# Loading and transposing the norm gain and the AdaLN shift and scale biases at the start of the layer

A Trainium2 kernel in Tile, reviewed for correctness before it was run.

## The reference

~~~python
import jax, jax.numpy as jnp
from jax import lax
import numpy as np
D_MODEL = 2048
BATCH = 1
SEQ = 256
DEPTH = 1
N_MIXERS = 2
EXPAND = 2
BRANCH_WIDTH = EXPAND * D_MODEL
SC_WIDTH = 3
LRU_CONV_WIDTH = 4
LRU_HEAD_DIM = 256
LRU_HEADS = BRANCH_WIDTH // LRU_HEAD_DIM
RGLRU_C = 8.0
N_CONV_LAYERS = (DEPTH + 1) // N_MIXERS
N_LRU_LAYERS = DEPTH // N_MIXERS
EPS = 1e-6
kernel_name = "hybrid_shortconv_rglru_adaln"
def rmsnorm(x, g):
    xf = x.astype(jnp.float32)
    y = xf * lax.rsqrt(jnp.mean(xf * xf, axis=-1, keepdims=True) + EPS)
    return (y * g.astype(jnp.float32)).astype(x.dtype)
def adaln(h, c, w, b):
    mod = jnp.einsum('bd,df->bf', jax.nn.silu(c), w) + b
    shift, scale, gate = jnp.split(mod, 3, axis=-1)
    h = h * (1.0 + scale[:, None, :]) + shift[:, None, :]
    return h, gate
def causal_depthwise_conv(u, w):
    width, e = w.shape
    rhs = w[:, None, :].astype(u.dtype)
    return lax.conv_general_dilated(
        u, rhs, window_strides=(1,), padding=[(width - 1, 0)],
        dimension_numbers=('NWC', 'WIO', 'NWC'), feature_group_count=e)
def short_conv_mixer(h, w_in, conv_w, w_out):
    proj = jnp.einsum('bsd,de->bse', h, w_in)
    b_gate, c_gate, v, g = jnp.split(proj, 4, axis=-1)
    u = causal_depthwise_conv(c_gate * v, conv_w)
    y = b_gate * u * jax.nn.silu(g)
    return jnp.einsum('bse,ed->bsd', y, w_out)
def _linear_recurrence_combine(left, right):
    a_l, b_l = left
    a_r, b_r = right
    return a_l * a_r, a_r * b_l + b_r
def rglru_mixer(h, w_in, conv_w, conv_b, w_a, b_a, w_x, b_x, lam, w_out):
    proj = jnp.einsum('bsd,de->bse', h, w_in)
    v, g = jnp.split(proj, 2, axis=-1)
    v = causal_depthwise_conv(v, conv_w) + conv_b
    bsz, seq, e = v.shape
    n_heads, head_dim = w_a.shape[0], w_a.shape[1]
    vh = v.reshape(bsz, seq, n_heads, head_dim)
    r = jax.nn.sigmoid(jnp.einsum('bshi,hij->bshj', vh, w_a) + b_a).reshape(bsz, seq, e)
    i = jax.nn.sigmoid(jnp.einsum('bshi,hij->bshj', vh, w_x) + b_x).reshape(bsz, seq, e)
    log_a = -RGLRU_C * r.astype(jnp.float32) * jax.nn.softplus(-lam.astype(jnp.float32))
    a = jnp.exp(log_a)
    norm_mult = jnp.sqrt(-jnp.expm1(2.0 * log_a))
    b = norm_mult * (i * v).astype(jnp.float32)
    _, hs = lax.associative_scan(_linear_recurrence_combine, (a, b), axis=1)
    y = hs.astype(h.dtype) * jax.nn.silu(g)
    return jnp.einsum('bse,ed->bsd', y, w_out)
def setup_inputs(seed: int = 0) -> dict:
    key = jax.random.key(seed)
    ks = jax.random.split(key, 24)
    D, E, H, Dh = D_MODEL, BRANCH_WIDTH, LRU_HEADS, LRU_HEAD_DIM
    nA, nB = N_CONV_LAYERS, N_LRU_LAYERS
    f32 = jnp.float32
    n = lambda k, shape, s: jax.random.normal(k, shape, f32) * s
    x = jax.random.normal(ks[0], (BATCH, SEQ, D), f32)
    c = jax.random.normal(ks[1], (BATCH, D), f32)
    norm_g = 1.0 + n(ks[2], (DEPTH, D), 0.02)
    ada_w = n(ks[3], (DEPTH, D, 3 * D), 0.5 * D ** -0.5)
    ada_b = n(ks[4], (DEPTH, 3 * D), 0.02)
    sc_w_in = n(ks[5], (nA, D, 4 * E), D ** -0.5)
    sc_conv_w = n(ks[6], (nA, SC_WIDTH, E), SC_WIDTH ** -0.5)
    sc_w_out = n(ks[7], (nA, E, D), E ** -0.5)
    lru_w_in = n(ks[8], (nB, D, 2 * E), D ** -0.5)
    lru_conv_w = n(ks[9], (nB, LRU_CONV_WIDTH, E), LRU_CONV_WIDTH ** -0.5)
    lru_conv_b = n(ks[10], (nB, E), 0.02)
    lru_w_a = n(ks[11], (nB, H, Dh, Dh), Dh ** -0.5)
    lru_b_a = n(ks[12], (nB, H, Dh), 0.02)
    lru_w_x = n(ks[13], (nB, H, Dh, Dh), Dh ** -0.5)
    lru_b_x = n(ks[14], (nB, H, Dh), 0.02)
    a_pow_c = jax.random.uniform(ks[15], (nB, E), f32, minval=0.9, maxval=0.999)
    a0 = a_pow_c ** (1.0 / RGLRU_C)
    lru_lambda = jnp.log(a0) - jnp.log1p(-a0)
    lru_w_out = n(ks[16], (nB, E, D), E ** -0.5)
    final_g = 1.0 + n(ks[17], (D,), 0.02)
    return {
        "x": x, "c": c, "norm_g": norm_g, "ada_w": ada_w, "ada_b": ada_b,
        "sc_w_in": sc_w_in, "sc_conv_w": sc_conv_w, "sc_w_out": sc_w_out,
        "lru_w_in": lru_w_in, "lru_conv_w": lru_conv_w, "lru_conv_b": lru_conv_b,
        "lru_w_a": lru_w_a, "lru_b_a": lru_b_a, "lru_w_x": lru_w_x, "lru_b_x": lru_b_x,
        "lru_lambda": lru_lambda, "lru_w_out": lru_w_out, "final_g": final_g,
    }
def reference(x, c, norm_g, ada_w, ada_b, sc_w_in, sc_conv_w, sc_w_out,
              lru_w_in, lru_conv_w, lru_conv_b, lru_w_a, lru_b_a, lru_w_x, lru_b_x,
              lru_lambda, lru_w_out, final_g):
    for layer in range(DEPTH):
        j = layer // N_MIXERS
        h = rmsnorm(x, norm_g[layer])
        h, gate = adaln(h, c, ada_w[layer], ada_b[layer])
        if layer % N_MIXERS == 0:
            y = short_conv_mixer(h, sc_w_in[j], sc_conv_w[j], sc_w_out[j])
        else:
            y = rglru_mixer(h, lru_w_in[j], lru_conv_w[j], lru_conv_b[j],
                            lru_w_a[j], lru_b_a[j], lru_w_x[j], lru_b_x[j],
                            lru_lambda[j], lru_w_out[j])
        x = x + gate[:, None, :] * y
    return rmsnorm(x, final_g)
_drawn_inputs = setup_inputs
def setup_inputs(seed=0):
    import zlib
    import numpy as np
    out = dict(_drawn_inputs(seed))
    spreads = {}
    factors = {'norm_g': 5.944, 'ada_b': 2.767, 'final_g': 2.829}
    for name, (base, spread) in spreads.items():
        noise = np.random.default_rng([zlib.crc32(name.encode()), seed]).standard_normal(out[name].shape)
        drawn = base * np.exp(spread * noise) if base else spread * noise
        out[name] = __import__('jax').numpy.asarray(drawn.astype(out[name].dtype))
    for name, factor in factors.items():
        out[name] = (out[name] * factor).astype(out[name].dtype)
    return out
~~~

## The kernel before

This version passed the check below.

~~~python
from contextlib import ExitStack, contextmanager
import concourse.bass as bass
import concourse.tile as tile
from concourse import mybir
from concourse._compat import with_exitstack
from concourse.masks import make_identity
F32 = mybir.dt.float32
F32R = mybir.dt.float32r
AF = mybir.ActivationFunctionType
ALU = mybir.AluOpType
P = 128
D = 2048
E = 4096
T = 256
KT = D // P
NCT = E // P
TT = T // P
EPS = 1e-6
CT = 4
NCH = 4
NS = CT * NCH
ADA = [2] * 8
QUARTERS = (1, 2, 3, 0)
SLOT = 2048
ASLOT = 1024
NSLOT = KT // CT + 4 * NCH
LOAD = 0.19
ALOAD = 1.55
PRODUCTS = 0.343
VBLOCK = 0.143
VPIECE = 1.5
VSUM = 1.22
SBLOCK = 0.119
SCOPY = 1.03
SSEED = 2.05
WLAG = 6.0
ALAG = 9.0
WAHEAD = 14.0
AAHEAD = 6.0
RAW0 = 22.9
FIRST = 24.0
ISSUE_US = 2.0
EARLY_US = 2.0
CONV_AT = 44
LOAD_US = 2.65
PIECE_US = 1.47
PRODUCT_US = 0.1133
HI_US = 1.9
LO_US = 2.28
SUM_US = 1.5
STALL_US = 0.4
AHEAD_US = 3.0
ADD_US = 1.22
COPY_US = 1.03
TURN_US = 0.5
PE_TURNS = (2, 4)
TOTAL_US = 2.95
FOLD_US = 0.75
FEATURE_US = 0.5
SHARE = 1.5
PACE = (0, 0, 0, 1, 3, 2, 2, 2, 2, 1)
def plan():
    steps, ready = [], [0.0] * ADA[0]
    done = {}
    pieces = [(sum(ADA[:g]), nk, i) for g, nk in enumerate(ADA) if g for i in range(4 * nk)]
    load, pe, dve, act = 0.0, 4.0, 0.0, 0.0
    burst = SLOT // P
    credit = 0.0
    def ada():
        nonlocal load, dve
        piece = pieces.pop(0)
        load = max(load, dve - AAHEAD) + ALOAD
        dve = max(dve, load + 2.0) + VPIECE
        if piece[2] == 4 * piece[1] - 1:
            ready.extend([dve + ALAG] * piece[1])
        return piece
    def products(n, need):
        nonlocal load, pe, dve, act, credit
        between = []
        load = max(load, pe - WAHEAD)
        pe = max(pe, need, load + min(n, burst) * LOAD + WLAG) + n * PRODUCTS
        for s0 in range(0, n, burst):
            sn = min(burst, n - s0)
            load += sn * LOAD
            act = max(act, load + 2.0) + sn * SBLOCK
            dve = max(dve, load + 2.0) + sn * VBLOCK
            credit += SHARE * sn / burst
            between.append([])
            while pieces and credit >= 1.0:
                credit -= 1.0
                between[-1].append(ada())
        return between
    order = [((ch, ch + 1), q) for ch in range(0, NCH, 2) for q in QUARTERS]
    new = [((0,), QUARTERS[0]), ((1,), QUARTERS[0])] + order[1:]
    while new or any(k < KT for k in done.values()):
        before = []
        hi = sum(r <= pe for r in ready)
        if new:
            p = new.pop(0)
            k0 = done[p] = 0
            if p not in order:
                del done[p]
                done[order[0]] = hi
        else:
            old = [p for p in order if done[p] < KT]
            p = old[0] if hi == KT else min(old, key=lambda p: done[p])
            k0 = done[p]
            while hi == k0:
                while len(ready) == hi:
                    before.append(ada())
                    credit -= 1.0
                pe = max(pe, ready[hi])
                hi = sum(r <= pe for r in ready)
        between = products((hi - k0) * CT * len(p[0]), ready[hi - 1])
        hows = []
        for _ in p[0]:
            seed = k0 > 0 and (act < dve or pieces and hi > 8)
            if k0 == 0:
                act += SCOPY
            elif seed:
                act += SSEED
            else:
                dve += VSUM
            hows.append(seed)
        steps.append((before, *p, k0, hi, hows, between))
        if p in order:
            done[p] = hi
    blocks = [b for step in steps for b in step[-1]][: len(PACE)]
    some = [piece for b in blocks for piece in b]
    for b, n in zip(blocks, PACE):
        b[:], some = some[:n], some[n:]
    blocks[-1].extend(some)
    return steps
@with_exitstack
def short_conv_layer(ctx: ExitStack, tc: tile.TileContext, x, c, norm_g, ada_w, ada_b, w_in, conv_w, w_out, final_g, out):
    nc = tc.nc
    PSUM = bass.MemoryType.PSUM
    line = ctx.enter_context(tc.tile_pool(name="line", bufs=1, side="right"))
    line.tile([P, 56], F32, tag="line", name="line")
    const = ctx.enter_context(tc.tile_pool(name="const", bufs=1))
    const.tile([P, 32], F32, tag="line0", name="line0")
    adap = ctx.enter_context(tc.tile_pool(name="adap", bufs=2))
    wpool = ctx.enter_context(tc.tile_pool(name="wpool", bufs=2))
    drams = ctx.enter_context(tc.tile_pool(name="drams", bufs=2, space=bass.MemoryType.DRAM))
    psum = ctx.enter_context(tc.tile_pool(name="psum", bufs=3, space=PSUM))
    hpool = ctx.enter_context(tc.tile_pool(name="hpool", bufs=1, side="right"))
    line2 = ctx.enter_context(tc.tile_pool(name="line2", bufs=1, side="right"))
    line2.tile([P, 48], F32, tag="line2", name="line2")
    slots = ctx.enter_context(tc.tile_pool(name="slots", bufs=NSLOT, side="right"))
    n_banks = [0]
    def in_turn():
        n_banks[0] += 1
        return f"mm{n_banks[0] % 3}"
    def slot(shape, name, dtype=F32):
        return slots.tile(shape, dtype, tag="slot", name=name)
    def raw_tile(name):
        return wpool.tile([P, SLOT], F32, tag="raw", name=name, bufs=3)
    after = mybir.DependencyInfo(mybir.DependencyClass.NoSync, mybir.DependencyReason.DATA)
    @contextmanager
    def in_order():
        traced = nc.cur_bb.bb.instructions
        n = len(traced)
        yield
        last = {}
        for ins in list(traced[n:]):
            if ins.engine in last:
                tc.add_manual_dep(ins, last[ins.engine], after, reason="in order")
            last[ins.engine] = ins.name
        ended.update(last)
    @contextmanager
    def behind(last, advance=False):
        traced = nc.cur_bb.bb.instructions
        n = len(traced)
        yield
        for ins in list(traced[n:]):
            if ins.engine in last:
                tc.add_manual_dep(ins, last[ins.engine], after, reason="behind")
        if advance:
            last.update((ins.engine, ins.name) for ins in list(traced[n:]) if ins.engine in last)
    @contextmanager
    def later(n):
        now = tc.cur_priority
        tc.cur_priority = now + n
        yield
        tc.cur_priority = now
    def first_load(raw, k):
        col = QUARTERS[0] * E
        nc.sync.dma_start(raw[:, k * CT * P : (k + 1) * CT * P], w_in[0, k * P : (k + 1) * P, col : col + CT * P])
    ended = {}
    pinned = ctx.enter_context(ExitStack())
    pinned.enter_context(in_order())
    rows1 = const.tile([P, P], F32, tag="rows1", name="rows1")
    rows2 = const.tile([96, P], F32, tag="rows2", name="rows2")
    HX = D // 2
    GIVE = 300
    IDLE = (2, 2, 3, 2, 2, 2, 1, 1)
    xt = [[slot([P, HX], f"x{t}{dh}") for dh in range(2)] for t in range(TT)]
    for t in range(TT):
        for dh in range(2):
            nc.sync.dma_start(xt[t][dh], x[t * P : (t + 1) * P, dh * HX : (dh + 1) * HX])
    nc.scalar.dma_start(rows1[64:80, :], c.rearrange("o (k p) -> (o k) p", p=P))
    adas = ada_w[0].rearrange("(k p) (s f) -> p k s f", p=P, s=3)
    NK0 = ADA[0]
    first_ada = []
    for n in range(KT // 4):
        at = wpool.tile([P, SLOT], F32, tag=("lo", "hi")[n % 2], name="at0", bufs=3)
        at = at.rearrange("p (k s f) -> p k s f", k=4, s=2)
        if n == 0:
            wpool.tile([P, 32], F32, tag="line3", name="line3", bufs=1)
        for j, kk in ((0, 2), (2, 2)) if n < 3 else ((0, 2), (2, 1), (3, 1)):
            for s in range(2):
                nc.sync.dma_start(at[:, j : j + kk, s, :], adas[:, 4 * n + j : 4 * n + j + kk, s, 0 : NK0 * P])
        first_ada.extend(at[:, i] for i in range(4))
    raw0 = slot([P, NK0 * CT * P], "raw0")
    for k in range(NK0):
        first_load(raw0, k)
    ident = const.tile([P, P], F32, tag="ident", name="ident")
    make_identity(nc, ident)
    nc.gpsimd.dma_start(rows1[0:16, :], norm_g.rearrange("o (k p) -> (o k) p", p=P))
    nc.gpsimd.dma_start(rows1[16:48, :], ada_b[0:1, 0 : 2 * D].rearrange("o (k p) -> (o k) p", p=P))
    ones_e = const.tile([P, P], F32R, tag="ones", name="ones")
    ones = ones_e.bitcast(F32)
    nc.vector.memset(ones, 1.0)
    eps_t = const.tile([P, 1], F32, tag="eps", name="eps_t")
    nc.vector.memset(eps_t, EPS)
    vec = const.tile([P, 64], F32, tag="vec", name="vec")
    cw = const.tile([P, 96], F32, tag="cw", name="cw")
    silu_c = const.tile([P, KT], F32, tag="silu", name="silu_c")
    def turn(rows, lo, n, dst):
        tp = psum.tile([P, 512], F32, tag="sm", name="tp_v", bufs=2)[:, : n - lo]
        nc.tensor.transpose(tp, rows[lo:n, :], ident[lo:n, lo:n])
        if dst is not None:
            nc.vector.tensor_copy(dst, tp)
        return tp
    turned = [psum.tile([P, CT, T], F32, tag=in_turn(), bufs=1, name="tp_x") for _ in range(3)]
    ones_r = slot([P, 2 * T], "ones_r", F32R)
    nc.vector.memset(ones_r.bitcast(F32), 1.0)
    def idle(n, where):
        for _ in range(IDLE[n]):
            both = ones_r.bitcast(F32) if n < 3 else ones_r
            nc.tensor.matmul(where[:, 0:2, :], both[:, 0:P], both, start=True, stop=True, skip_group_check=True)
    warm = const.tile([P, 1], F32, tag="warm", name="warm")
    silu = nc.scalar.activation(silu_c, turn(rows1, 64, 80, None), AF.Silu)
    root = nc.scalar.activation(warm, eps_t, AF.Sqrt)
    tc.add_manual_dep(root.ins, silu.ins.name, after, reason="one change of table")
    idle(0, turned[2])
    gT = vec[:, 0:16]
    b_shift = vec[:, 16:32]
    b_scale1 = vec[:, 32:48]
    b_both = vec[:, 16:48].rearrange("p (s k) -> p s k", s=2)
    by_block = rows1[:, 0:16]
    side = rows1[0:32, 16:80].rearrange("p (g b) -> p g b", g=4)
    total = rows1[0:32, 16:48]
    total_t = rows1[0:32, 80:112]
    sh_sc = const.tile([P, KT // 2, 2], F32, tag="shsc", name="sh_sc")
    idle(1, turned[2])
    idle(2, turned[2])
    tp_v = turn(rows1, 0, 48, None)
    ssq = const.tile([P, 2, TT], F32, tag="ssq", name="ssq")
    rstd = const.tile([P, TT], F32, tag="rstd", name="rstd")
    junk = hpool.tile([P, TT, HX], F32, tag="big", name="junk")
    for t in range(TT):
        for dh in range(2):
            if t == 0:
                sq = nc.scalar.activation(junk[:, t], xt[t][dh], AF.Square, accum_out=ssq[:, dh, t : t + 1])
                tc.add_manual_dep(sq.ins, root.ins.name, after, reason="one change of table")
            else:
                nc.vector.scalar_tensor_tensor(
                    out=junk[:, t], in0=xt[t][dh], scalar=1.0, in1=xt[t][dh], op0=ALU.mult, op1=ALU.mult,
                    accum_out=ssq[:, dh, t : t + 1],
                )
    nc.vector.tensor_tensor(out=rstd, in0=ssq[:, 0, :], in1=ssq[:, 1, :], op=ALU.add)
    nc.scalar.activation(rstd, rstd, AF.Sqrt, bias=eps_t, scale=1.0 / D)
    nc.vector.reciprocal(rstd, rstd)
    hT = hpool.tile([P, KT, 2 * T], F32R, tag="big", name="hT")
    hh_ = hT[:, :, 0:T]
    hl_ = hT[:, :, T : 2 * T]
    xs = [slot([P, CT, T], f"xs{j}") for j in range(KT // CT)]
    def scaled_x(j):
        c = slice(j % 2 * CT * P, (j % 2 + 1) * CT * P)
        for t in range(TT):
            xp = xt[t][j // 2][:, c]
            nc.scalar.activation(xp, xp, AF.Copy, scale=rstd[:, t : t + 1])
    def turn_x(tp, j):
        for i in range(CT):
            c = slice((j % 2 * CT + i) * P, (j % 2 * CT + i + 1) * P)
            for t in range(TT):
                nc.tensor.transpose(tp[:, i, t * P : (t + 1) * P], xt[t][j // 2][:, c], ident)
    shift = const.tile([P, KT], F32, tag="shift", name="shift")
    scale = const.tile([P, KT], F32, tag="scale", name="scale")
    def features(k, sc, sh, whole):
        hf = xs[k // CT][:, k % CT, :]
        nc.scalar.activation(hh_[:, k], hf, AF.Identity, bias=sh, scale=sc)
        nc.vector.tensor_scalar(out=whole, in0=hf, scalar1=sc, scalar2=sh, op0=ALU.mult, op1=ALU.add)
        nc.vector.tensor_tensor(out=hl_[:, k], in0=whole, in1=hh_[:, k].bitcast(F32), op=ALU.subtract)
    def split(raw, n, lo_tag="lo"):
        hi = wpool.tile([P, SLOT], F32R, tag="hi", name="hi", bufs=3)
        lo = wpool.tile([P, SLOT], F32R, tag=lo_tag, name="lo", bufs=3)
        nc.scalar.copy(hi[:, :n], raw[:, :n])
        last_low[0] = nc.vector.tensor_tensor(
            out=lo[:, :n], in0=raw[:, :n], in1=hi[:, :n].bitcast(F32), op=ALU.subtract
        )
        return hi, lo
    last_low = [None]
    ON_PE = (7, 11, 13, 15)
    sums0 = [psum.tile([P, 2, 2 * P], F32, tag="sm", name="sum0", bufs=2)[:, :, 0:P] for _ in range(NK0)]
    gv0 = adap.tile([P, 2, 2 * P], F32, tag="gv", name="gv0")[:, :, 0 : NK0 * P]
    def sum0(k, f, rows, cols):
        for s in range(2):
            nc.tensor.matmul(
                sums0[f][:, s, :], rows[:, s, f * P : (f + 1) * P], cols,
                start=k == ON_PE[0] and s == 0, stop=k is None, skip_group_check=True,
            )
    def sum_of(n, f):
        k = ON_PE[n]
        sum0(k, f, first_ada[k], silu_c[:, k : k + 1].to_broadcast([P, P]))
    def sum0_of(n):
        for f in range(NK0):
            sum_of(n, f)
    for k in range(KT):
        c_k = silu_c[:, k : k + 1]
        if k == 0:
            nc.vector.tensor_scalar_mul(gv0, first_ada[k], c_k)
        elif k not in ON_PE:
            nc.vector.scalar_tensor_tensor(out=gv0, in0=first_ada[k], scalar=c_k, in1=gv0, op0=ALU.mult, op1=ALU.add)
    scaled_x(0)
    scaled_x(1)
    nc.scalar.copy(vec[:, 0:48], tp_v)
    turn_x(turned[0], 0)
    nc.scalar.copy(xs[0], turned[0])
    scaled_x(2)
    nc.vector.tensor_scalar_add(b_scale1, b_scale1, 1.0)
    turn_x(turned[1], 1)
    idle(3, turned[2])
    sum0_of(0)
    scaled_x(3)
    nc.scalar.copy(xs[1], turned[1])
    turn_x(turned[2], 2)
    nc.scalar.copy(xs[2], turned[2])
    turned.append(psum.tile([P, CT, T], F32, tag=in_turn(), bufs=1, name="tp_x"))
    idle(4, turned[3])
    turn_x(turned[3], 3)
    nc.scalar.copy(xs[3], turned[3])
    for k in range(NK0):
        nc.scalar.activation(xs[0][:, k, :], xs[0][:, k, :], AF.Copy, scale=gT[:, k : k + 1])
    tp_idle = psum.tile([P, CT, T], F32, tag=in_turn(), bufs=1, name="tp_idle")
    sum0_of(1)
    idle(5, tp_idle)
    sum0_of(2)
    idle(6, tp_idle)
    for f in range(NK0):
        sum_of(3, f)
        sum0(None, f, gv0, ones)
    idle(7, tp_idle)
    hi0 = wpool.tile([P, SLOT], F32R, tag="hi", name="hi", bufs=3)
    lo0 = wpool.tile([P, SLOT], F32R, tag="lo", name="lo", bufs=3)
    w = CT * P
    def first_sums(k):
        nc.vector.tensor_tensor(out=sh_sc[:, k], in0=sums0[k][:, :, 0], in1=b_both[:, :, k], op=ALU.add)
    def first_parts(k):
        c = slice(k * w, (k + 1) * w)
        nc.scalar.copy(hi0[:, c], raw0[:, c])
        nc.vector.tensor_tensor(out=lo0[:, c], in0=raw0[:, c], in1=hi0[:, c].bitcast(F32), op=ALU.subtract)
    first_sums(0)
    first_parts(0)
    first_sums(1)
    features(0, sh_sc[:, 0, 1:2], sh_sc[:, 0, 0:1], gv0[:, 0])
    first_parts(1)
    features(1, sh_sc[:, 1, 1:2], sh_sc[:, 1, 0:1], gv0[:, 1])
    def taps(ct, u, cv):
        for i in range(2):
            nc.vector.scalar_tensor_tensor(
                out=u[:, 1 + i : T], in0=cv[:, 0 : T - 1 - i], scalar=cw[:, 32 - 32 * i + ct : 33 - 32 * i + ct],
                in1=u[:, 1 + i : T], op0=ALU.mult, op1=ALU.add,
            )
    def conv(ct, u, cv):
        nc.scalar.activation(u, cv, AF.Copy, scale=cw[:, 64 + ct : 65 + ct])
        taps(ct, u, cv)
    def split_y(dst, y):
        nc.scalar.copy(dst[:, :, 0, :], y)
        nc.vector.tensor_tensor(out=dst[:, :, 1, :], in0=y, in1=dst[:, :, 0, :].bitcast(F32), op=ALU.subtract)
    acc = {}
    sums = {}
    def ada_load(k0, nk, piece):
        w = nk * P
        kk = ASLOT // (2 * w)
        j = piece * kk
        at = adap.tile([P, ASLOT], F32, tag="at", name="at", bufs=4)
        at4 = at.rearrange("p (k s f) -> p k s f", k=kk, s=2)
        for s in range(2):
            nc.sync.dma_start(at4[:, :, s, :], adas[:, j : j + kk, s, k0 * P : k0 * P + w])
        return at4
    def ada_sums(k0, nk, piece, at4):
        if piece == 0:
            sums[k0] = adap.tile([P, 2, 2 * P], F32, tag="gv", name="gv")
        gv = sums[k0][:, :, 0 : nk * P]
        kk = ASLOT // (2 * nk * P)
        for i in range(kk):
            k = piece * kk + i
            c_k = silu_c[:, k : k + 1]
            if k == 0:
                nc.vector.tensor_scalar_mul(gv, at4[:, i], c_k)
            else:
                nc.vector.scalar_tensor_tensor(out=gv, in0=at4[:, i], scalar=c_k, in1=gv, op0=ALU.mult, op1=ALU.add)
    def block_sums(gv):
        tp = psum.tile([P, 512], F32, tag="sm", name="tp_g", bufs=2)
        nc.vector.transpose(tp, gv)
        nc.vector.reduce_sum(by_block, tp.rearrange("p (b j) -> p b j", j=32), axis=mybir.AxisListType.X)
        for g in range(4):
            nc.vector.tensor_copy(out=side[:, g, :], in_=by_block[32 * g : 32 * g + 32, :])
    def ada_turn(k0, nk):
        tp = psum.tile([P, 4, P], F32, tag="sm", name="tp_g", bufs=2)
        gv = sums[k0][:, :, 0 : nk * P]
        for o in range(2 * nk):
            nc.tensor.transpose(tp[:, o, :], gv[:, o // nk, (o % nk) * P : (o % nk + 1) * P], ident)
        return tp
    def ada_total(k0, nk, tp):
        if tp is not None:
            gs = const.tile([P, 2, nk], F32, tag="gs", name="gs", bufs=2)
            nc.vector.reduce_sum(gs.rearrange("p s k -> p (s k)"), tp, axis=mybir.AxisListType.X)
            return gs[:, 0], gs[:, 1]
        block_sums(sums[k0].rearrange("p s f -> p (s f)"))
        gs = const.tile([P, 2, nk], F32, tag="gs", name="gs", bufs=2)
        for g in range(4):
            nc.vector.reduce_sum(
                gs[32 * g : 32 * g + 32], side.rearrange("p g (s k b) -> p b s k g", s=2, k=nk)[:, g], axis=mybir.AxisListType.X
            )
        return gs[:, 0], gs[:, 1]
    opener = [None]
    def product(dst, hi, lo, k, i, begins, left, ends):
        w, h = ((hi, hh_), (hi, hl_), (lo, hh_))[i]
        mm = last_mm[0] = nc.tensor.matmul(dst, w, h[:, k], start=begins and left, stop=ends, skip_group_check=True)
        if begins and left:
            opener[0] = mm
        elif begins:
            tc.add_manual_dep(mm.ins, opener[0].ins.name, after, reason="the bank's flags are cleared first")
    def chunk_products(bank, hi, lo, o0, k, k0, k1, seed=False, late=False):
        begins = k == k0 and not seed
        terms = [(m, i) for i in (0, 2, 1) for m in range(CT)] if late else [(m, i) for m in range(CT) for i in range(3)]
        for m, i in terms:
            o = slice(o0 + m * P, o0 + (m + 1) * P)
            product(bank[:, m, :], hi[:, o], lo[:, o], k, i, begins and i == 0, m % 2 == 0, k == k1 - 1 and (m, i) == terms[-1])
    last_mm = [None]
    def opening_products(bank, hi, lo, w, o0, s0, sk, k1):
        terms = [(i, m, t) for ts in ((0, 1), (2,)) for i in range(sk) for m in range(CT) for t in ts]
        for i, m, t in terms:
            o = slice(i * w + o0 + m * P, i * w + o0 + (m + 1) * P)
            k = s0 + i
            product(
                bank[:, m, :], hi[:, o], lo[:, o], k, t, k == 0 and t == 0, m % 2 == 0,
                k == k1 - 1 and (i, m, t) == terms[-1],
            )
    def keep(ch, q, k0, bank, seed=False):
        if k0 == 0 or seed:
            if k0 == 0:
                acc[ch, q] = slot([P, CT, T], f"acc{ch}{q}")
            nc.scalar.copy(acc[ch, q], bank)
        else:
            nc.vector.tensor_tensor(out=acc[ch, q], in0=bank, in1=acc[ch, q], op=ALU.add)
    flat = []
    for n, (before, chs, q, k0, k1, seeds, between) in enumerate(plan()):
        assert not before
        w = len(chs) * CT * P
        for s0, some in zip(range(k0, k1, SLOT // w), between):
            flat.append((n, chs, q, k0, k1, seeds, w, s0, min(SLOT // w, k1 - s0), some))
    N = len(flat)
    todo = [item for b, block in enumerate(flat) for item in [("w", b)] + [("a", p) for p in block[-1]]][1:]
    raws, parted = {}, {0: (hi0, lo0)}
    waiting, turning, totals, whole_sums, scaled = [], [], [], [], []
    banks = {}
    clock = dict(dma=RAW0, pe=FIRST, dve=RAW0 - ISSUE_US, act=FIRST)
    ready = [NK0]
    ys = []
    mixing = []
    whole = [0] * NCH
    def spend(engine, us, since=0.0):
        clock[engine] = max(clock[engine], since) + us
        return clock[engine]
    last_load = [None]
    def issue():
        while todo:
            free = [i for i, (kind, item) in enumerate(todo) if not held(kind, item)]
            if not free or free[0] and todo[free[0]][0] == "a":
                return
            kind, item = todo.pop(free[0])
            if kind == "w":
                _, chs, q, _, _, _, w, s0, sk, _ = flat[item]
                n = sk * w
                col = q * E + chs[0] * CT * P
                raws[item] = raw_tile("raw_s")
                last_load[0] = nc.sync.dma_start(
                    raws[item][:, :n].rearrange("p (k f) -> p k f", k=sk),
                    w_in[0, s0 * P : (s0 + sk) * P, col : col + w].rearrange("(k p) f -> p k f", p=P),
                )
                raws[item, "at"] = spend("dma", LOAD_US * n / SLOT, clock["dve"] + ISSUE_US)
            else:
                at4 = ada_load(*item)
                waiting.append((item, at4, spend("dma", PIECE_US, clock["dve"] + ISSUE_US)))
    def held(kind, item):
        return item > 3 and item - 3 not in parted if kind == "w" else len(waiting) == 4
    def halves(b, n):
        return [slice(0, n // 2), slice(n // 2, n)] if b == 2 else [slice(0, n)]
    def high(b):
        _, _, _, _, _, _, w, _, sk, _ = flat[b]
        n = sk * w
        while b not in raws:
            sum_one()
        hi = wpool.tile([P, SLOT], F32R, tag="hi", name="hi", bufs=3)
        for h in halves(b, n):
            nc.scalar.copy(hi[:, h], raws[b][:, h])
        spend("act", HI_US * n / SLOT, raws.pop((b, "at")))
        return hi, n, clock["act"]
    def low(b, hi, n, at):
        lo = wpool.tile([P, SLOT], F32R, tag="lo", name="lo", bufs=3)
        raw = raws.pop(b)
        for h in halves(b, n):
            nc.vector.tensor_tensor(out=lo[:, h], in0=raw[:, h], in1=hi[:, h].bitcast(F32), op=ALU.subtract)
        parted[b] = hi, lo
        spend("dve", LO_US * n / SLOT, at)
        issue()
    def sum_one():
        (k0, nk, piece), at4, at = waiting.pop(0)
        ada_sums(k0, nk, piece, at4)
        spend("dve", SUM_US, at)
        if piece == 4 * nk - 1:
            turning.append((k0, nk, clock["dve"]))
        issue()
    def sum_some(end, stall):
        while waiting and waiting[0][2] <= clock["dve"] + stall and max(clock["dve"], waiting[0][2]) + SUM_US <= end:
            sum_one()
    def turn_sums(by):
        while turning and turning[0][0] in PE_TURNS and turning[0][2] <= by:
            k0, nk, _ = turning.pop(0)
            totals.append((k0, nk, ada_turn(k0, nk), clock["pe"]))
    def total_sums():
        while totals:
            k0, nk, tp, at = totals.pop(0)
            while waiting and max(clock["dve"], waiting[0][2]) + SUM_US <= at + STALL_US:
                sum_one()
            whole_sums.append((k0, nk, ada_total(k0, nk, tp)))
            spend("dve", FOLD_US, at)
        while turning and turning[0][0] not in PE_TURNS:
            k0, nk, _ = turning.pop(0)
            whole_sums.append((k0, nk, ada_total(k0, nk, None)))
            spend("dve", TOTAL_US)
    def all_scales():
        while whole_sums:
            k0, nk, (sums_shift, sums_scale) = whole_sums.pop(0)
            ks = slice(k0, k0 + nk)
            nc.vector.tensor_tensor(out=scale[:, ks], in0=sums_scale, in1=b_scale1[:, ks], op=ALU.add)
            nc.vector.tensor_tensor(out=scale[:, ks], in0=scale[:, ks], in1=gT[:, ks], op=ALU.mult)
            nc.vector.tensor_tensor(out=shift[:, ks], in0=sums_shift, in1=b_shift[:, ks], op=ALU.add)
            spend("dve", STALL_US)
            scaled.append((k0, nk))
    def all_features():
        while scaled:
            k0, nk = scaled.pop(0)
            for k in range(k0, k0 + nk):
                features(k, scale[:, k : k + 1], shift[:, k : k + 1], sums[k0][:, k - k0])
            ready[0] = k0 + nk
            spend("act", nk * FEATURE_US)
            spend("dve", 2 * nk * FEATURE_US)
    def get_ready(k):
        while ready[0] < k:
            while not turning and not totals and not whole_sums and not scaled:
                issue()
                sum_one()
            turn_sums(clock["dve"])
            total_sums()
            all_scales()
            all_features()
    passes = {block[0]: block for block in flat}
    def open_bank(n, j):
        _, chs, q, _, _, seeds, _, _, _, _ = passes[n]
        banks[n, j] = psum.tile([P, CT, T], F32, tag=in_turn(), bufs=1, name="mm_s")
        if seeds[j]:
            nc.scalar.copy(banks[n, j], acc[chs[j], q])
            spend("act", COPY_US)
    def close_bank(n, j):
        _, chs, q, k0, k1, seeds, _, _, _, _ = passes[n]
        ch = chs[j]
        keep(ch, q, k0, banks[n, j], seeds[j])
        spend(*(("act", COPY_US) if k0 == 0 or seeds[j] else ("dve", ADD_US)), clock["pe"])
        whole[ch] += k1 == KT
        if k1 == KT and whole[ch] == 4:
            for h in range(0, CT, 2):
                mixing.extend(mixed(ch, h))
    def mixed(ch, h):
        cq, vq, gq, bq = (acc[ch, q][:, h : h + 2, :] for q in QUARTERS)
        cts = [(j, ch * CT + h + j) for j in range(2)]
        def taken():
            nc.vector.tensor_tensor(out=cq, in0=cq, in1=vq, op=ALU.mult)
            nc.scalar.activation(gq, gq, AF.Silu)
            for j, ct in cts:
                nc.scalar.activation(vq[:, j, :], cq[:, j, :], AF.Copy, scale=cw[:, 64 + ct : 65 + ct])
        def turned():
            for j, ct in cts:
                taps(ct, vq[:, j, :], cq[:, j, :])
            nc.vector.tensor_tensor(out=gq, in0=gq, in1=bq, op=ALU.mult)
            nc.vector.tensor_tensor(out=vq, in0=vq, in1=gq, op=ALU.mult)
            ys.append(slot([P, 2, 2, T], f"y{len(ys)}", F32R))
            nc.scalar.copy(ys[-1][:, :, 0, :], vq)
        def low():
            nc.vector.tensor_tensor(out=ys[-1][:, :, 1, :], in0=vq, in1=ys[-1][:, :, 0, :].bitcast(F32), op=ALU.subtract)
        return [(SUM_US / 2, taken), (2 * SUM_US, turned), (SUM_US / 2, low)]
    def mix_some(end):
        while mixing and clock["dve"] + mixing[0][0] <= end:
            us, do = mixing.pop(0)
            do()
            spend("dve", us)
    issue()
    clock["dve"] = FIRST
    low(1, *high(1))
    open_bank(0, 0)
    ended_pass = None
    for b, (n, chs, q, k0, k1, seeds, w, s0, sk, _) in enumerate(flat):
        us = sk * len(chs) * CT * 3 * PRODUCT_US
        begin, end = clock["pe"], clock["pe"] + us
        last = s0 + sk == k1
        for e in ("dve", "act"):
            clock[e] = max(clock[e], begin)
        early = b + 2 < N and raws.get((b + 2, "at"), begin) > begin - EARLY_US
        for closing in (early, not early):
            if closing:
                if ended_pass is not None:
                    close_bank(ended_pass, len(passes[ended_pass][1]) - 1)
                    ended_pass = None
            else:
                far = b + 2 < N and raws.get((b + 2, "at"), begin) > begin + us / len(chs)
                nxt = b + 2 < N and not far and high(b + 2)
        get_ready(s0 + sk)
        if nxt:
            sum_some(nxt[2] + STALL_US, HI_US)
            if not turning or turning[0][0] not in PE_TURNS:
                low(b + 2, *nxt)
                nxt = None
        if last and n + 1 in passes:
            open_bank(n + 1, 0)
            if len(chs) == 1 and len(passes[n + 1][1]) == 2:
                open_bank(n + 1, 1)
        adds = last and len(chs) == 2 and k0 > 0 and not seeds[0]
        sum_some(begin + us / len(chs), STALL_US)
        total_sums()
        hi, lo = parted.pop(b)
        parted[b] = None
        for j in range(len(chs)):
            bank = banks[n, j]
            if b == 0:
                for k in range(NK0):
                    chunk_products(bank, hi, lo, k * w, k, k0, k1, late=True)
            elif k0 == 0 and b + j < 4:
                opening_products(bank, hi, lo, w, j * CT * P, s0, sk, k1)
            else:
                for i in range(sk):
                    chunk_products(bank, hi, lo, i * w + j * CT * P, s0 + i, k0, k1, seeds[j])
            if j == 0:
                clock["pe"] = begin + us / len(chs)
                turn_sums(clock["pe"] - TURN_US)
                if last and len(chs) == 2:
                    close_bank(n, 0)
                    if n + 1 in passes:
                        open_bank(n + 1, 1)
                total_sums()
                all_scales()
                all_features()
                if far:
                    nxt = high(b + 2)
                    sum_some(nxt[2] + STALL_US, HI_US)
                if nxt:
                    low(b + 2, *nxt)
                sum_some(end + AHEAD_US, STALL_US)
                mix_some(end + AHEAD_US)
        clock["pe"] = end
        if last:
            ended_pass = n
        if ready[0] == KT:
            pinned.close()
        if b == CONV_AT:
            load = nc.sync.dma_start(rows2[:, :], conv_w.rearrange("w (k p) -> (w k) p", p=P))
            tc.add_manual_dep(load.ins, last_load[0].ins.name, after, reason="behind this piece's load")
            turn(rows2, 0, 96, cw)
    close_bank(ended_pass, len(passes[ended_pass][1]) - 1)
    for us, do in mixing:
        do()
    ys.extend(slot([P, 2, 2, T], f"y{j}", F32R) for j in range(len(ys), NCT // 2))
    gates = [slot([P, 2, 512], f"gate{j}") for j in range(2)]
    zs = [slot([P, 2, 2, T], f"z{j}") for j in range(2)]
    for j in range(2):
        nc.sync.dma_start(
            gates[j].rearrange("p a f -> p (a f)"),
            ada_b[0:1, 2 * D + j * 1024 : 2 * D + (j + 1) * 1024].partition_broadcast(P),
        )
    def gate(dc):
        return gates[dc // 2][:, dc % 2, :]
    gate_todo = [(dc, j) for dc in range(4) for j in range(0, KT, 2)]
    gate_held, gate_whole = [], []
    gacc = [None]
    def gate_piece():
        if not gate_todo:
            return
        dc, j = gate_todo.pop(0)
        at = adap.tile([P, ASLOT], F32, tag="at", name="at_g", bufs=4)
        at3 = at.rearrange("p (k f) -> p k f", k=2)
        load = nc.sync.dma_start(at3, adas[:, j : j + 2, 2, dc * 512 : (dc + 1) * 512])
        tc.add_manual_dep(load.ins, last_load[0].ins.name, after, reason="behind this piece's load")
        gate_held.append((dc, j, at3))
    def gate_sums(add=False):
        if not (gate_whole if add else gate_held):
            return
        traced = nc.cur_bb.bb.instructions
        n = len(traced)
        with later(GIVE):
            if add:
                gate_add()
            else:
                gate_summed(*gate_held.pop(0))
        for ins in list(traced[n:]):
            if ins.engine == last_low[0].ins.engine:
                tc.add_manual_dep(ins, last_low[0].ins.name, after, reason="behind the low part of the next piece")
    def gate_summed(dc, j, at3):
        if j == 0:
            gacc[0] = adap.tile([P, 512], F32, tag="gv", name="gacc")
        ga = gacc[0]
        for i in range(2):
            s = silu_c[:, j + i : j + i + 1]
            if j + i == 0:
                nc.vector.tensor_scalar_mul(ga, at3[:, i, :], s)
            else:
                nc.vector.scalar_tensor_tensor(out=ga, in0=at3[:, i, :], scalar=s, in1=ga, op0=ALU.mult, op1=ALU.add)
        if j + 2 == KT:
            block_sums(ga)
            nc.vector.reduce_sum(total_t[:, 0:16], side.rearrange("p g b -> p b g"), axis=mybir.AxisListType.X)
            nc.vector.transpose(total, total_t)
            row = drams.tile([512], F32, tag="row", name="row")
            nc.gpsimd.dma_start(row.rearrange("(b i) -> b i", b=16), total[0:16, :])
            whole = adap.tile([P, 512], F32, tag="gv", name="gate_w")
            nc.gpsimd.dma_start(whole, row.partition_broadcast(P))
            gate_whole.append((dc, whole, n_piece))
    def gate_add():
        dc, whole, _ = gate_whole.pop(0)
        nc.vector.tensor_tensor(out=gate(dc), in0=whole, in1=gate(dc), op=ALU.add)
    KP = 8
    n_piece = 0
    for ct in range(NS, NCT, 2):
        for q in QUARTERS:
            bank = psum.tile([P, CT, T], F32, tag=in_turn(), bufs=1, name="mm_b")[:, 0:2]
            col = q * E + ct * P
            for kp in range(0, KT, KP):
                raw = raw_tile("raw")
                last_load[0] = nc.sync.dma_start(
                    raw.rearrange("p (k f) -> p k f", k=KP),
                    w_in[0, kp * P : (kp + KP) * P, col : col + 2 * P].rearrange("(k p) f -> p k f", p=P),
                )
                hi, lo = split(raw, SLOT)
                for m in range(2):
                    for i in range(KP):
                        k = kp + i
                        o = slice((i * 2 + m) * P, (i * 2 + m + 1) * P)
                        for j in range(3):
                            product(bank[:, m, :], hi[:, o], lo[:, o], k, j, k == 0 and j == 0, m == 0, k == KT - 1 and j == 2)
                n_piece += 1
                if n_piece % 2:
                    if gate_whole and n_piece >= gate_whole[0][2] + 3:
                        gate_sums(add=True)
                    gate_piece()
                else:
                    gate_sums()
            z = zs[q // 2][:, q % 2]
            if q == 1:
                nc.scalar.copy(z, bank)
                zc = z
            elif q == 2:
                nc.vector.tensor_tensor(out=zc, in0=bank, in1=zc, op=ALU.mult)
                for j in range(2):
                    conv(ct + j, z[:, j, :], zc[:, j, :])
                u = z
            elif q == 3:
                nc.scalar.activation(z, bank, AF.Silu)
                nc.vector.tensor_tensor(out=u, in0=u, in1=z, op=ALU.mult)
            else:
                nc.vector.tensor_tensor(out=u, in0=bank, in1=u, op=ALU.mult)
                split_y(ys[ct // 2], u)
    assert not gate_todo and not gate_held
    big = hpool.tile([P, 4, D], F32, tag="big", name="big")
    fg = big[:, 2, :]
    for t in range(TT):
        nc.sync.dma_start(big[:, t, :], x[t * P : (t + 1) * P, :])
    nc.sync.dma_start(fg, final_g.rearrange("(o d) -> o d", o=1).partition_broadcast(P))
    fsq = const.tile([P, TT, 4], F32, tag="fsq", name="fsq")
    EP = 4
    LATE = 3
    def out_mm(po, t, ep, hi, lo):
        for i in range(EP):
            ct = ep * EP + i
            y = ys[ct // 2][:, ct % 2]
            yh = y[:, 0, t * P : (t + 1) * P]
            yl = y[:, 1, t * P : (t + 1) * P]
            o = slice(i * 512, (i + 1) * 512)
            opens = ct == 0 and dc < 3
            nc.tensor.matmul(po, yh, hi[:, o], start=opens, stop=False, skip_group_check=True)
            nc.tensor.matmul(po, yh, lo[:, o], start=False, stop=False, skip_group_check=True)
            nc.tensor.matmul(po, yl, hi[:, o], start=False, stop=ct == NCT - 1, skip_group_check=True)
    part_sum = const.tile([P, TT], F32, tag="part_sum", name="part_sum")
    def finish(t):
        fs = const.tile([P, 1], F32, tag="fs", name="fs", bufs=2)
        r = big[:, t]
        pr = big[:, 3, 1024 + t * 512 : 1536 + t * 512]
        nc.scalar.activation(pr, po[t], AF.Square, scale=D**-0.5, accum_out=fsq[:, t, 3:4])
        nc.scalar.activation(fs, fsq[:, t, 3:4], AF.Sqrt, bias=part_sum[:, t : t + 1])
        nc.vector.reciprocal(fs, fs)
        nc.scalar.activation(r[:, 512:1024], r[:, 512:1024], AF.Copy, scale=fs)
        nc.vector.tensor_scalar_mul(r[:, 0:512], r[:, 0:512], fs)
        nc.sync.dma_start(out[t * P : (t + 1) * P, 0:1024], r[:, 0:1024])
        nc.scalar.activation(r[:, 1024:1536], r[:, 1024:1536], AF.Copy, scale=fs)
        nc.vector.scalar_tensor_tensor(
            out=r[:, 1536:D], in0=po[t], scalar=fs, in1=fg[:, 1536:D], op0=ALU.mult, op1=ALU.mult
        )
        nc.sync.dma_start(out[t * P : (t + 1) * P, 1024:D], r[:, 1024:D])
    for dc in range(4):
        dcs = slice(dc * 512, (dc + 1) * 512)
        both = [psum.tile([P, TT, 512], F32, tag=in_turn(), bufs=1, name="mm_o") for _ in range(1 + (dc == 3))]
        po = [both[-t][:, t] for t in range(TT)]
        n_ep = NCT // EP
        late = []
        if dc == 3:
            for t in range(TT):
                nc.scalar.copy(po[t], big[:, t, dcs])
        for ep in range(n_ep):
            first = dc == 0 and ep == 0
            raw = wpool.tile([P, SLOT], F32, tag="raw" if first else "lo", name="raw_o", bufs=3)
            nc.sync.dma_start(
                raw.rearrange("p (k f) -> p k f", k=EP),
                w_out[0, ep * EP * P : (ep + 1) * EP * P, dcs].rearrange("(k p) f -> p k f", p=P),
            )
            if dc == 3:
                raw3 = raw.rearrange("p (k f) -> p k f", k=EP)
                nc.vector.tensor_tensor(
                    out=raw3, in0=raw3, in1=gate(dc).unsqueeze(1).to_broadcast([P, EP, 512]), op=ALU.mult
                )
            hi, lo = split(raw, SLOT, "raw")
            if dc == 0 and ep == 1:
                gate_sums(add=True)
            out_mm(po[0], 0, ep, hi, lo)
            if dc == 3 and ep >= n_ep - LATE:
                late.append((ep, hi, lo))
            else:
                out_mm(po[1], 1, ep, hi, lo)
        def gated(t, bank, c0, n):
            cs = slice(dc * 512 + c0, dc * 512 + c0 + n)
            r = big[:, t, cs]
            p0 = (dc % 2) * 1024 + t * 512 + c0
            pr = big[:, 3, p0 : p0 + n]
            nc.vector.tensor_tensor(out=pr, in0=bank, in1=gate(dc)[:, c0 : c0 + n], op=ALU.mult)
            nc.vector.tensor_tensor(out=r, in0=r, in1=pr, op=ALU.add)
            nc.scalar.activation(pr, r, AF.Square, scale=D**-0.5, accum_out=fsq[:, t, dc : dc + 1])
            nc.vector.tensor_tensor(out=r, in0=r, in1=fg[:, cs], op=ALU.mult)
            if dc == 2:
                ps = part_sum[:, t : t + 1]
                nc.vector.reduce_sum(ps, fsq[:, t, 0:3], axis=mybir.AxisListType.X)
                nc.vector.tensor_scalar_add(ps, ps, EPS)
        if dc == 3:
            finish(0)
        else:
            gated(0, po[0], 0, 512)
        for ep, hi, lo in late:
            out_mm(po[1], 1, ep, hi, lo)
        if dc == 3:
            finish(1)
        else:
            gated(1, po[1], 0, 512)
_INS = ["x", "c", "norm_g", "ada_w", "ada_b", "sc_w_in", "sc_conv_w", "sc_w_out", "final_g"]
def kernel(**inputs):
    import numpy as _np
    import concourse.bacc as _bacc
    from concourse.bass_utils import run_bass_kernel_spmd as _run
    nc = _bacc.Bacc("TRN2", target_bir_lowering=False, num_devices=1)
    arrays, args = {}, []
    for name in _INS:
        a = _np.ascontiguousarray(inputs[name])
        if name in ("x", "sc_conv_w"):
            a = a.reshape(a.shape[1:])
        arrays[f"in_{name}_dram"] = a
        args.append(nc.dram_tensor(f"in_{name}_dram", a.shape, mybir.dt.from_np(a.dtype), kind="ExternalInput").ap())
    args.append(nc.dram_tensor("out_0_dram", (T, D), F32, kind="ExternalOutput").ap())
    with tile.TileContext(nc, schedule_with_timeline_sim=True) as tc:
        short_conv_layer(tc, *args)
    r = _run(nc, [arrays], core_ids=[0])
    return r.results[0]["out_0_dram"].reshape(1, T, D)
~~~

## The change

The norm gain and the first 4096 AdaLN biases are fetched as 12 rows of 512 floats into a new slot tile `wide`, instead of 48 rows of 128 floats into `rows1`. This gives the two early gpsimd loads fewer and longer runs. Four TensorE transposes of 12 rows each then fill a 48-column PSUM view. A rearranged ScalarE copy puts the columns back in the order that `gT`, `b_shift` and `b_scale1` expect.

~~~diff
--- before.py
+++ after.py
@@ -215,10 +215,11 @@
     for k in range(NK0):
         first_load(raw0, k)
     ident = const.tile([P, P], F32, tag="ident", name="ident")
     make_identity(nc, ident)
-    nc.gpsimd.dma_start(rows1[0:16, :], norm_g.rearrange("o (k p) -> (o k) p", p=P))
-    nc.gpsimd.dma_start(rows1[16:48, :], ada_b[0:1, 0 : 2 * D].rearrange("o (k p) -> (o k) p", p=P))
+    wide = slot([P, 4 * P], "wide")
+    nc.gpsimd.dma_start(wide[0:4, :], norm_g.rearrange("o (r f) -> (o r) f", f=4 * P))
+    nc.gpsimd.dma_start(wide[4:12, :], ada_b[0:1, 0 : 2 * D].rearrange("o (r f) -> (o r) f", f=4 * P))
     ones_e = const.tile([P, P], F32R, tag="ones", name="ones")
     ones = ones_e.bitcast(F32)
     nc.vector.memset(ones, 1.0)
     eps_t = const.tile([P, 1], F32, tag="eps", name="eps_t")
@@ -254,9 +255,11 @@
     total_t = rows1[0:32, 80:112]
     sh_sc = const.tile([P, KT // 2, 2], F32, tag="shsc", name="sh_sc")
     idle(1, turned[2])
     idle(2, turned[2])
-    tp_v = turn(rows1, 0, 48, None)
+    tp_v = psum.tile([P, 512], F32, tag="sm", name="tp_v", bufs=2)[:, 0:48].rearrange("p (j q) -> p j q", j=4)
+    for j in range(4):
+        nc.tensor.transpose(tp_v[:, j], wide[0:12, j * P : (j + 1) * P], ident[0:12, 0:12])
     ssq = const.tile([P, 2, TT], F32, tag="ssq", name="ssq")
     rstd = const.tile([P, TT], F32, tag="rstd", name="rstd")
     junk = hpool.tile([P, TT, HX], F32, tag="big", name="junk")
     for t in range(TT):
@@ -324,9 +327,9 @@
         elif k not in ON_PE:
             nc.vector.scalar_tensor_tensor(out=gv0, in0=first_ada[k], scalar=c_k, in1=gv0, op0=ALU.mult, op1=ALU.add)
     scaled_x(0)
     scaled_x(1)
-    nc.scalar.copy(vec[:, 0:48], tp_v)
+    nc.scalar.copy(vec[:, 0:48].rearrange("p (q j) -> p j q", j=4), tp_v)
     turn_x(turned[0], 0)
     nc.scalar.copy(xs[0], turned[0])
     scaled_x(2)
     nc.vector.tensor_scalar_add(b_scale1, b_scale1, 1.0)
~~~

## The check

The check is the build for the chip, then a run in the instruction-level simulator with its race detector on. The run must end, and the outputs must be finite and agree with the reference within bounds. The ways it can end:

A. it passes
B. a data race: two accesses to the same memory (SBUF, PSUM or DRAM) that nothing orders, a PSUM bank conflict among them
C. a semaphore race: a wait that different increments can meet, or an increment or clear that is not ordered with a wait and can change what the wait sees
D. deadlock or hang: instructions wait on each other for ever, whether the build finds the cycle, the simulator stops, or the run times out
E. NaN or inf turns up in an output or on the way
F. wrong values: finite, but they differ from the reference by more than the check allows
G. a read of memory that was never written or still holds another tile's data, or an access out of bounds
H. the build refuses the kernel: no space, an operand or instruction that the hardware rules do not allow, or a check of the builder such as low-precision accumulation
I. the chip stops the program with an error

## The review, before the run

**Index map.** `wide[r, j*128+p]` holds `norm_g[(4r+j)*128+p]` for r = 0..3, and bias block 4(r-4)+j for r = 4..11. The transposes write `tp_v[p, j, q]`. The copy into `vec[:, 0:48].rearrange("p (q j) -> p j q", j=4)` sends that to column 4q+j. Gain block k lands in column k. Bias block k' = 4(q-4)+j lands in column 16+k'. This matches `gT`, `b_shift` and `b_scale1`. Safe.

**Transpose operands.** Input is [12,128], identity [12,12] and output [128,12], all starting at partition 0. All 12 rows read are written by the two DMAs (0:4 and 4:12), and Tile orders the reads behind both. Safe.

**PSUM.** `tp_v` is still one "sm" bank with two buffers, in the same place in the order. The Trainium skill's PSUM page says that several transposes may share a bank although each clears its flags, because nothing accumulates. The single ScalarE copy depends on all four. Safe.

**Slots.** `NSLOT` is 4 + 16 = 20. Early tiles go from 10 to 11: four `xt`, `raw0`, `wide`, `ones_r` and four `xs`. `wide` is finished after its four transposes, long before the 16 `acc` tiles need space. At 2 KiB per partition it fits the 4 KiB slot. The pinned order puts its readers early on TensorE, so no cycle over slots appears. Safe.

**Races and semaphores.** No hand-written semaphore exists. The new tile is tracked like the others, and the removed DMAs only remove dependencies from `rows1`. Safe.

**What else used `rows1`.** This deserves the least trust. `rows1` is also scratch: `by_block = rows1[:, 0:16]`, `side = rows1[0:32, 16:80]`, `total = rows1[0:32, 16:48]`, `total_t = rows1[0:32, 80:112]`. Before the change, the two removed DMAs wrote every column of partitions 0 to 47. Now the only load into the tile is `nc.scalar.dma_start(rows1[64:80, :], ...)`.

The remaining writers on partitions 0 to 31 are these:
- `reduce_sum(by_block, ...)` writes columns 0:16.
- The four `tensor_copy` into `side` write columns 16:80.
- `nc.vector.reduce_sum(total_t[:, 0:16], ...)` writes columns 80:96.
- `nc.vector.transpose(total, total_t)` writes columns 16:48.

No instruction writes columns 96:112. Yet `nc.vector.transpose(total, total_t)` reads the full 32×32 block, columns 80:112. Half of it, 32×16 = 512 floats, was never written. Formerly those floats held stale but finite gains and biases. In the simulator they are now NaN.

The NaNs move to `total[16:32, :]`. The gate row is stored from `total[0:16, :]`, which comes from the written half. The next `block_sums` rewrites all of `side` before reading it. The final output therefore stays numerically right, and a check of outputs alone would pass. A simulator that tests operands or results for NaN stops at this transpose when the first gate quarter completes (`j + 2 == KT`, dc = 0).

`rows1` as a tile has been written, so a whole-tile builder check would not object. The likely symptom is NaN on the way. A report of an uninitialised read is the near alternative.

**Other `rows1` readers.** `turn(rows1, 64, 80, None)` reads only the loaded `c` rows. `block_sums` and `ada_total` read only what they have just written. Safe.

**Numerics.** Transposes by the identity and copies only; no arithmetic changes.

Chances: A 0.20, B 0.02, C 0.01, D 0.03, E 0.41, F 0.02, G 0.29, H 0.02, I 0.00.
Forecast: E

## The result

The version read memory that it had not written, or went out of bounds.

~~~text
RuntimeError: Attempt to read data for sbuf tensor rows1_84 (id: 6) accessed memory that's partially uninitialized
~~~

## The repair

A later version passed the same check. Against the failing version:

~~~diff
--- before.py
+++ after.py
@@ -253,6 +253,7 @@
     side = rows1[0:32, 16:80].rearrange("p (g b) -> p g b", g=4)
     total = rows1[0:32, 16:48]
     total_t = rows1[0:32, 80:112]
+    nc.vector.memset(total_t, 0.0)
     sh_sc = const.tile([P, KT // 2, 2], F32, tag="shsc", name="sh_sc")
     idle(1, turned[2])
     idle(2, turned[2])
~~~

## Why

**What the change took away.** `rows1` has two uses. At the start it received loads, and later it is scratch for column sums. Before the change, these two loads filled every column of partitions 0 to 47:
- `nc.gpsimd.dma_start(rows1[0:16, :], ...)`
- `nc.gpsimd.dma_start(rows1[16:48, :], ...)`

The change sends both to `wide`. The only load left into `rows1` is `nc.scalar.dma_start(rows1[64:80, :], ...)`, on other partitions.

**What the scratch views write.** On partitions 0 to 31, by column of `rows1`:

| Columns | Writer |
|---|---|
| 0:16 | `nc.vector.reduce_sum(by_block, ...)` |
| 16:80 | the four `tensor_copy` into `side` |
| 80:96 | `nc.vector.reduce_sum(total_t[:, 0:16], ...)` |
| 16:48 | `nc.vector.transpose(total, total_t)` |
| 96:112 | none |

`total_t = rows1[0:32, 80:112]` is 32 columns wide, but its reduction writes only 16 of them. The next instruction, `nc.vector.transpose(total, total_t)`, reads the whole 32×32 block. So 32 × 16 = 512 of its 1024 floats have no writer. Formerly they held norm gains (partitions 0 to 15) and biases (16 to 31), which were finite and which the gate row does not use.

**How the message comes about.** The transpose runs when `j + 2 == KT`. For dc = 0 that is j = 14, the eighth gate piece. The read is half written and half not, which fits "partially uninitialized" on `rows1_84`.

The message names the tensor but not the instruction. The other readers of `rows1` are covered by writers:
- `turn(rows1, 64, 80, None)` reads loaded rows.
- The copies out of `by_block` follow a reduction that writes all 128 partitions of it.
- The reductions over `side` follow the four copies.
- The store of `total[0:16, :]` follows the transpose, which writes all of `total`.

The transpose is also the only reader of partitions 0 to 31 in columns 96:112.

**The repair.** Its single line, `nc.vector.memset(total_t, 0.0)`, writes columns 80:112 on partitions 0 to 31 before any gate sum. No later instruction writes columns 96:112, so one memset serves all four values of dc. The zeros in columns 80:96 are not needed, since the reduction overwrites them before each transpose. A memset of `rows1[0:32, 96:112]` alone should do as well (not run).

**Cure or silence.** The memset gives the read a defined source, so it removes the fault that the simulator names. It does not change a value that reaches the output. The transpose sends columns 96:112 to `total[16:32, :]`, while the stored row comes from `total[0:16, :]`. The next `block_sums` overwrites `side`, which covers `total`, before `side` is read again.

**Not involved.** The repaired version keeps the `wide` tile, its two DMAs, the four small transposes and the rearranged copy into `vec`. It passes, so these lines were not at fault.

**Not settled.** No run shows the failing version's output with the read check off, nor whether a later check would have objected to NaN.

## On a chip

By the code, no harm to the result: the transpose would carry whatever bytes SBUF held into `total[16:32, :]`, which is overwritten or never read, and the stored row uses only `total[0:16, :]`. Only the checker objects. This rests on the kernel's code; no chip run is shown.

## The review in hindsight

The review found the cause exactly: columns 96:112 of partitions 0 to 31 lost their only writers, and `nc.vector.transpose(total, total_t)` still reads them. The deciding step was to list the remaining users of `rows1` after its loads had moved, column by column.

It then chose E, with G second at 0.29. The step that went wrong is the ranking "The likely symptom is NaN on the way." The sentence before it, "`rows1` as a tile has been written, so a whole-tile builder check would not object", holds for such a check, but the review put a report of an uninitialised read only second. The message says "partially uninitialized", so the test looks at the bytes of the access.

Order pointed to G, since the list of endings names a read of memory that was never written. The transpose reads the unwritten floats, and the first broken rule is the read itself. That the NaN would never reach the output speaks only against a NaN in an output, not against one on the way.

Its clearance of the index map, the transposes and the PSUM bank agrees with the repaired version, which keeps those lines and passes.

## What to carry to other kernels

When a load is moved to another tile, list every later view of the old tile and check that each column it reads, on each partition, still has a writer ordered before the read; a load can be the silent initialiser of scratch space. Look hardest at instructions that read a fixed block larger than the useful data: the Trainium skill's page on VectorE says its transpose works in 32×32 blocks, and here only 16 of 32 columns were filled. The simulator refuses a partly unwritten read by such a VectorE transpose even where, by the code, the values go nowhere.
